# A change to a kernel

A Trainium2 kernel in Tile. Each change is traced through the code before it is run; then its result is given, and at the end why.

## The inputs

From the reference program:

~~~python
D_MODEL = 1024
BATCH = 1
SEQ = 256
DEPTH = 4
N_MIXERS = 3
BLOCK = 128
N_BUCKETS = 32
MAX_DISTANCE = 128
N_BIAS_CH = 16
DA_HEADS = 8
DA_QK_DIM = 64
DA_V_DIM = 2 * DA_QK_DIM
SB_HEADS = 16
SB_DIM = D_MODEL // SB_HEADS
SW_Q_HEADS = 16
SW_KV_HEADS = 4
SW_DIM = 64
SW_WINDOW = 128
D_FF = 2752
CONV_W = 3
EPS = 1e-6
NEG = -1e30
N_A = (DEPTH + 2) // 3
N_B = (DEPTH + 1) // 3
N_C = DEPTH // 3
DEPTH_2 = 1
D_MIX = D_MODEL
N_ATTN_HEADS = 8
ATTN_HEAD_DIM = 64
D_ATTN = N_ATTN_HEADS * ATTN_HEAD_DIM
D_POOL = D_MIX - D_ATTN
POOL_WINDOWS = (2, 4, 8, 16)
N_POOL_GROUPS = len(POOL_WINDOWS)
POOL_GROUP_DIM = D_POOL // N_POOL_GROUPS
D_IN = 3 * D_ATTN + D_POOL
MOBA_BLOCK = 256
MOBA_TOPK = 3
Q_CHUNK = 32
N_MEM = 256
XA_HEADS = 4
XA_HEAD_DIM = D_MODEL // XA_HEADS
D_FF_2 = 2816
MACARON_WEIGHT = 0.5
RMS_EPS = 1e-6
_drawn_inputs = setup_inputs
def setup_inputs(seed=0):
    out = dict(first_inputs(seed))
    for name, value in second_inputs(seed + 1).items():
        if name != "x":
            out[name + "_2"] = value
    return out
def setup_inputs(seed=0):
    import zlib
    import numpy as np
    out = dict(_drawn_inputs(seed))
    spreads = {}
    factors = {'sw_sinks': 4.658}
    for name, (base, spread) in spreads.items():
        noise = np.random.default_rng([zlib.crc32(name.encode()), seed]).standard_normal(out[name].shape)
        drawn = base * np.exp(spread * noise) if base else spread * noise
        out[name] = __import__('jax').numpy.asarray(drawn.astype(out[name].dtype))
    for name, factor in factors.items():
        out[name] = (out[name] * factor).astype(out[name].dtype)
    return out
~~~

## The kernel

This version passes the check below. Parts that the changes do not touch are left out, as marked.

~~~python
import math
from contextlib import ExitStack, contextmanager
import numpy as np
import concourse.bacc as bacc
import concourse.bass as bass
import concourse.tile as tile
from concourse import bass_utils, mybir
F32 = mybir.dt.float32
F32R = mybir.dt.float32r
AF = mybir.ActivationFunctionType
OP = mybir.AluOpType
AX = mybir.AxisListType
PSUM = bass.MemoryType.PSUM
DRAM = bass.MemoryType.DRAM
P = 128
T = 256
D = 1024
KT = 8
DEPTH = 4
D_FF = 2752
D_FF2 = 2816
NEG = -1e30
EPS = 1e-6
N_UNITS = 564
N_CHUNKS = N_UNITS // 2
PLAN = [
# ... lines 27 to 34 left out
MIX_PLAN = dict(steps=(7, 13, 9, 7, 19, 1), last=(6, 17, 9, 10, 2, 7), norm="VVVV")
R_WAIT = (0, 4)
AHEAD = (3, 4, 4, 4)
XA_STEPS = (0, 13, 3, 6)
PACE = dict(mix=13, xa=8, ffn2=3)
NORM_AT = (24, 12, 16, 11)
V_AT = (6, 5, 4, 6)
POST_AT = (4, 3)
LAG = (9, 7, 8, 9)
WARM = 12
DIRECT_LAG = 7
GAINS = (
    ["attn_norm%d" % i for i in range(DEPTH)] + ["ffn_norm%d" % i for i in range(DEPTH)]
    + ["final_norm", "ffn1_pre_g_2", "ffn1_post_g_2", "mix_pre_g_2", "mix_post_g_2", "xa_pre_g_2",
       "mem_g_2", "xa_post_g_2", "ffn2_pre_g_2", "ffn2_post_g_2"]
)
GAIN_COL = {n: KT * i for i, n in enumerate(GAINS)}
SUBLN_COL = KT * len(GAINS)
PSCALE_COL = SUBLN_COL + 2
SINK_COL = PSCALE_COL + 4
CONV_COL = SINK_COL + 32
N_UP = 43
N_VEC = CONV_COL + DEPTH * 4 * N_UP
SW_HEADS = []
for _p in range(2):
    for _r in range(4):
        SW_HEADS.append((8 * _p + _r, 8 * _p + 4 + _r))
def up_cols(i):
    if i < 21:
        return [np.arange(128 * i, 128 * i + 128), np.arange(D_FF + 128 * i, D_FF + 128 * i + 128)]
    a = np.arange(128 * 21, D_FF)
    return [np.concatenate([a, D_FF + a])]
def t5_bucket(dist):
    d = np.maximum(dist, 0)
    large = 16 + (np.log(np.maximum(d, 1).astype(np.float32) / 16) / math.log(8.0) * 16).astype(np.int32)
    return np.where(d < 16, d, np.minimum(large, 31))
class Act:
    def __init__(self, hl, stacked=None):
        self.hl, self.h, self.l, self.done, self.stacked = hl, hl[:, 0], hl[:, 1], set(), stacked
class Net:
    def __init__(self, tc, ctx, A):
# ... lines 76 to 80 left out
        pool = lambda n, b, **k: ctx.enter_context(tc.tile_pool(name=n, bufs=b, **k))
        self.const = pool("const", 1)
        self.res = pool("res", 1)
        self.stage = pool("stage", 4)
        self.wsp = pool("wsp", 5)
        self.tmp = pool("tmp", 2)
        self.pu = pool("pu", 3, space=PSUM)
        self.psd = pool("psd", 5, space=PSUM)
# ... lines 89 to 99 left out
        self.bt_bufs = 3
        self.lag = LAG[0]
        self.v_at = 5
    def dma_to(self, c):
        while self.n_dma <= min(c, N_CHUNKS - 1):
            i = self.n_dma
            t = self.stage.tile([P, 2048], F32, tag="stage", name="stage")
# ... lines 107 to 113 left out
            else:
                n = 2 if i == 1 else 1
                for q in range(n):
                    qs = slice(q * 2048 // n, (q + 1) * 2048 // n)
                    self.nc.sync.dma_start(out=t[:, qs], in_=self.A["w"][i, :, qs])
                    if i == 1 and q == 0:
                        self.nc.sync.dma_start(out=self.x[:, 6:8], in_=self.A["xT"][:, 6:8])
            self.chunks[i] = t
            self.n_dma += 1
    def split_to(self, u):
        while self.n_split <= min(u, N_UNITS - 1):
            self.dma_to(self.n_split // 2 + 3)
            gen = self.split_next(1024, self.lag)
            self.spawn(gen, next(gen))
    def split_next(self, step, lag=0):
        nc = self.nc
        i = self.n_split
        src = self.chunks[i // 2][:, (i % 2) * 1024:(i % 2) * 1024 + 1024]
        hi = self.wsp.tile([P, 1024], F32R, tag="whi", name="whi")
        lo = self.wsp.tile([P, 1024], F32R, tag="wlo", name="wlo")
# ... lines 134 to 142 left out
    def take(self, n=1):
        u, o = divmod(self.pos, 8)
        assert o + n <= 8
        if o <= 4 < o + n or o == 4:
            self.split_to(u + self.AHEAD)
            self.wunits.pop(u - 1, None)
        self.pos += n
        hi, lo = self.wunits[u]
        return hi[:, o * 128:(o + n) * 128], lo[:, o * 128:(o + n) * 128]
    def wblock(self, name, idx, rows, cols):
        self.rec.append((name, idx, rows, cols))
        return self.take(1)
    def mm(self, out, lhsT, rhs, start, stop):
        self.nc.tensor.matmul(out, lhsT, rhs, start=start, stop=stop, skip_group_check=True)
    def fm(self, specs, act, kts, first=True, last=True, rows=None, wide=False):
        ah, al = act.h, act.l
        for kt in kts:
            rw = rows[kt] if rows is not None else np.arange(128 * kt, 128 * kt + 128)
            while kt not in act.done:
                self.tick(act)
            for out, name, idx, cols, clear in specs:
                hi, lo = self.wblock(name, idx, rw, cols)
                start, stop = first and clear and kt == kts[0], last and kt == kts[-1]
                if wide:
                    if kt == act.stacked:
                        self.mm(out[:, 0], hi, ah[:, kt], start, False)
                        self.mm(out[:, 0], lo, al[:, kt], False, stop)
                    else:
                        self.mm(out, hi, act.hl[:, :, kt], start, False)
                        self.mm(out[:, 0], lo, ah[:, kt], False, stop)
                else:
                    self.mm(out, hi, ah[:, kt], start, False)
                    self.mm(out, hi, al[:, kt], False, False)
                    self.mm(out, lo, ah[:, kt], False, stop)
                self.tick()
    def tm(self, outs, name, idx, cols, act):
        ah, al = act.h, act.l
        n = len(cols) // 128
        shared = n == 2
        for kt in range(KT):
# ... lines 183 to 191 left out
            self.tick()
    def spawn(self, gen, delay=0, act=None):
        self.side.append([self.pos + delay, gen, act])
    def tick(self, force=False):
        for item in list(self.side):
            if item in self.side and (force is True or item[0] <= self.pos or force and item[2] is force):
                try:
                    item[0] = self.pos + next(item[1])
                except StopIteration:
                    self.side.remove(item)
    def drain(self):
        while self.side:
            self.tick(True)
    def ubank(self):
        return self.pu.tile([P, 512], F32, tag="u", name="u")
    def sbank(self):
        return self.psd.tile([P, 512], F32, tag="s", name="s")
    def gain(self, name, j):
        c = GAIN_COL[name] + j
        return self.vec[:, c:c + 1]
    def pin(self):
        self.nc.scalar.preload_act_table_set("natural_log_exp_and_others")
    def zero(self, out):
        rows, n = out.shape[0], out.shape[-1]
        src = self.ones[P - rows:, 0:1].to_broadcast([rows, n])
        self.nc.scalar.activation(out, src, AF.Copy, scale=0.0)
    def exp_ln(self, out, in_, func, **kw):
        self.nc.scalar.activation(out, in_, func, **kw)
    def silu(self, out, in_):
        self.nc.scalar.activation(out, in_, AF.Silu)
    def new_act(self, tag="xt", pool=None):
        pool = pool or self.res
        return Act(pool.tile([P, 2, KT, T], F32R, tag=tag, name=tag))
    def scaled_split(self, act, j, src, gcol):
        nc = self.nc
        h, l = act.h, act.l
        act.done.add(j)
        nc.scalar.activation(h[:, j], src, AF.Copy, scale=gcol)
        nc.vector.scalar_tensor_tensor(l[:, j], src, gcol, h[:, j].bitcast(F32), op0=OP.mult, op1=OP.subtract)
    def sumsq(self, j, src, n=KT, scale=None, key="ss", late=False):
        nc = self.nc
        kw = {} if scale is None else {"scale": scale}
        if j == 0:
            self.acc[key] = self.tmp.tile([P, T], F32, tag="acc" + key, name="acc" + key, bufs=1)
            nc.scalar.activation(self.acc[key], src, AF.Square, **kw)
            return lambda: None
        sq = self.tmp.tile([P, T], F32, tag="sq", name="sq")
# ... lines 239 to 243 left out
        def add():
            nc.vector.tensor_tensor(self.acc[key], self.acc[key], sq, OP.add)
            self.summed[key] = j + 1
        return add
    def ones_sum(self, acc):
        ps = self.sbank()
        self.mm(ps[:, :T], self.ones, acc, True, self.late is None)
        if self.late is not None:
            self.mm(ps[:, :T], self.ones, self.late, False, True)
            self.late = None
        return ps[:, :T]
    def rsqrt_of(self, out, src, scale):
        nc = self.nc
        ln = self.tmp.tile([P, T], F32, tag="ln", name="ln", bufs=1)[:, 0:out.shape[-1]]
        self.exp_ln(ln, src, AF.Ln, scale=scale, bias=self.eps)
        self.exp_ln(out, ln, AF.Exp, scale=-0.5)
    def norm_r(self, key="ss"):
        r = self.tmp.tile([P, T], F32, tag="r", name="r")
        if key == "direct":
            self.rsqrt_of(r, self.total, 1.0 / D)
            return r
        assert self.summed.pop(key) == KT
        self.rsqrt_of(r, self.ones_sum(self.acc[key]), 1.0 / D)
        return r
    def start_norm(self, f=None, tok=False, delay=10, wait=0):
        self.r = self.rq = self.rtok = None
        def gen():
            while self.summed.get("ss") != KT:
                yield 1
            yield wait
            self.r = self.norm_r()
            if f is not None:
                self.rq = self.tmp.tile([P, T], F32, tag="rq", name="rq", bufs=1)
                self.nc.scalar.activation(self.rq, self.r, AF.Copy, scale=f)
            yield 8
            if tok:
                self.rtok = self.tok_r(self.r)
        self.spawn(gen(), delay)
    def start_direct(self):
        self.r = None
        def gen():
            while self.total is None:
                yield 1
            self.r = self.norm_r("direct")
        self.spawn(gen(), 8)
    def tok_r(self, r):
        ps = self.sbank()
        for t in range(2):
            self.nc.tensor.transpose(ps[:, 128 * t:128 * t + 128], r[:, 128 * t:128 * t + 128], self.ident)
        rt = self.tmp.tile([P, 2], F32, tag="rtok", name="rtok")
        self.nc.vector.tensor_copy(rt, ps[:, 0:T].rearrange("p (t c) -> p t c", t=2)[:, :, 0])
        return rt
    def feed(self, act, j, g, split=True):
        nc, src, gcol = self.nc, self.x[:, j], self.gain(g, j)
        nc.scalar.activation(act.h[:, j], src, AF.Copy, scale=gcol)
        add = self.sumsq(j, src)
        def low():
            nc.vector.scalar_tensor_tensor(act.l[:, j], src, gcol, act.h[:, j].bitcast(F32), op0=OP.mult,
                                           op1=OP.subtract)
            act.done.add(j)
            add()
            yield 0
        self.spawn(low(), 1, act)
    def out_proj(self, name, idx, act, rows, evac, order=tuple(range(KT))):
        cols = [np.arange(128 * c, 128 * c + 128) for c in range(KT)]
        banks = [self.ubank() for _ in range(3)]
        at = lambda c: banks[c // 2][:, (c % 2) * T:(c % 2) * T + T]
        def step(cs, i):
            self.fm([(at(c), name, idx, cols[c], c % 2 == 0) for c in cs], act, order[i:i + 1], i == 0, i == KT - 1,
                    rows=rows)
# ... lines 314 to 325 left out
    def residual_evac(self, act, g):
        def evac(c, ps):
            self.nc.vector.tensor_tensor(self.x[:, c], self.x[:, c], ps, OP.add)
            self.feed(act, c, g)
        return evac
    def copy(self, e, out, in_):
        if e == "A":
            self.nc.scalar.activation(out, in_, AF.Copy)
        else:
            self.nc.vector.tensor_copy(out, in_)
    def q_parts(self, pool, ps):
        q = self.scaled(pool, ps, self.rq, "q", 2)
        plan = self.plan
        qs = pool.tile([P, 2, T], F32R, tag="qs", name="qs")
        def gen():
            self.copy(plan["q_hi"], qs, q.unsqueeze(1).to_broadcast([P, 2, T]))
            yield plan["q"][1]
            for j in range(2):
                own, other = slice(64 * j, 64 * j + 64), slice(64 - 64 * j, 128 - 64 * j)
                nc = self.nc
                nc.vector.tensor_tensor(qs[other, j], q[own], qs[own, j].bitcast(F32), OP.subtract)
            self.made[id(qs)] = qs
        self.spawn(gen(), plan["q"][0])
        return qs
    def k_parts(self, pool, ps, tag="", bufs=2):
        k = self.scaled(pool, ps, self.r, "k", 2)
        plan = self.plan
        ks = pool.tile([P, 2, T], F32R, tag="ks" + tag, name="ks" + tag, bufs=bufs)
        kl = self.klow[self.n_klow % len(self.klow)]
        self.n_klow += 1
        def gen():
            self.copy(plan["k_hi"], ks, k.unsqueeze(1).to_broadcast([P, 2, T]))
            yield plan["k"][1]
            for j in range(2):
                own, other = slice(64 * j, 64 * j + 64), slice(64 - 64 * j, 128 - 64 * j)
                self.nc.vector.tensor_tensor(kl[own, j], k[own], ks[own, j].bitcast(F32), OP.subtract)
                self.copy(plan["k_lo"][j], ks[other, j], ks[own, j])
            self.made[id(ks)] = ks
        self.spawn(gen(), plan["k"][0])
        return ks, kl
    def parts_made(self, q, k):
        while id(q) not in self.made or id(k[0]) not in self.made:
            yield 1
    def head_product(self, out, j, q, queries, k, keys, keys_first=False):
        own = slice(64 * j, 64 * j + 64)
        if isinstance(k, tuple):
            ks, kl = k
            parts = [(q[:, j, queries], ks[:, j, keys]), (q[:, j, queries], kl[:, j, keys])]
        else:
            parts = [(q[own, queries], k[own, keys])]
        for n, (a, b) in enumerate(parts):
            if keys_first:
                a, b = b, a
            self.mm(out, a, b, n == 0, n == len(parts) - 1)
    def scores(self, pool, qT, kT, khalf, bt, init):
        nc = self.nc
        s = pool.tile([P, 2, 384], F32, tag="s", name="s")
        mx = pool.tile([P, 4], F32, tag="mx", name="mx")
# ... lines 384 to 394 left out
        nm = pool.tile([P, 4], F32, tag="nm", name="nm")
        sm = pool.tile([P, 4], F32, tag="sm", name="sm")
# ... lines 397 to 404 left out
    def transposed(self, pool, a, ps):
        for i, o in ((0, 0), (1, 128), (2, 256)):
            self.nc.tensor.transpose(ps[:, o:o + 128], a[:, o:o + 128], self.ident)
    def load_bias(self, pool, kind, chans):
        bt = pool.tile([P, 2, 256], F32, tag="bt", name="bt", bufs=self.bt_bufs)
        c0, c1 = chans
        if kind == "alibi":
            self.nc.sync.dma_start(out=bt, in_=self.A["alibi"][c0:c0 + 2].rearrange("h p c -> p h c"))
            return bt
        src = self.bt_d[kind]
        src = src[c0:c1 + 1:c1 - c0]
        self.nc.sync.dma_start(out=bt, in_=src.rearrange("h p c -> p h c"))
        return bt
    def da_head(self, pool, oT, h, slot, q, k, vget):
# ... lines 419 to 426 left out
        rs = pool.tile([P, 4], F32, tag="rs", name="rs")
        nc.vector.reciprocal(rs, sm)
        nc.vector.tensor_scalar(rs[:, 2:4], rs[:, 2:4], self.nlam[:, slot:slot + 1], None, op0=OP.mult)
        a = pool.tile([P, 384], F32, tag="a", name="a")
# ... lines 431 to 439 left out
        aT = pool.tile([P, 384], F32, tag="aT", name="aT")
# ... lines 441 to 449 left out
        sq = pool.tile([P, T], F32, tag="osq", name="osq")
# ... lines 451 to 455 left out
        ro = pool.tile([P, T], F32, tag="ro", name="ro")
        self.rsqrt_of(ro, ss, 1.0 / 128)
        yield steps[7]
        f = pool.tile([P, T], F32, tag="of", name="of")
# ... lines 460 to 465 left out
    def sb_block(self, pool, oT, b, q, k, vget):
        nc = self.nc
        steps = self.plan["last" if b == 7 else "steps"][1:]
        zm = pool.tile([P, 2, 384], F32, tag="s", name="zm")
        e = pool.tile([P, 2, 384], F32, tag="e", name="e")
        sp = pool.tile([P, 2, 384], F32, tag="sp", name="sp")
        sh = pool.tile([P, 2, 384], F32R, tag="sh", name="sh")
        sl = pool.tile([P, 2, 384], F32R, tag="sl", name="sl")
# ... lines 474 to 480 left out
        self.exp_ln(e, e, AF.Exp, scale=-1.0)
        self.exp_ln(e, e, AF.Ln, bias=1.0)
# ... lines 483 to 489 left out
        aT = pool.tile([P, 2, 384], F32, tag="aT2", name="aT2")
# ... lines 491 to 503 left out
    def pv_pair(self, oT, b, aT, vv, heads, wait):
        v, vo = vv
        po = self.sbank()
        for t, qs, ks in ((0, slice(0, 256), slice(0, 256)), (1, slice(128, 256), slice(256, 384))):
            for j in range(2):
                vs = slice(vo + 64 * heads[j], vo + 64 * heads[j] + 64)
                self.mm(po[64 * j:64 * j + 64, qs], v[:, t, vs], aT[:, j, ks], t == 0, t == 1)
        nc = self.nc
        nc.scalar.activation(oT.h[:, b], po[:, 0:T], AF.Copy)
        yield wait
        nc.vector.tensor_tensor(oT.l[:, b], po[:, 0:T], oT.h[:, b].bitcast(F32), OP.subtract)
        oT.done.add(b)
    def sm_block(self, pool, oT, b, q, k, vget, sinks, nxt, last):
# ... lines 517 to 527 left out
        if sinks is not None:
            es = pool.tile([P, 4], F32, tag="es", name="es")
# ... lines 530 to 534 left out
        rs = pool.tile([P, 4], F32, tag="rs", name="rs")
# ... lines 536 to 545 left out
        aT = pool.tile([P, 2, 384], F32, tag="aT2", name="aT2")
# ... lines 547 to 556 left out
    def scaled(self, pool, ps, r, tag, bufs=4):
        t = pool.tile([P, T], F32, tag=tag, name=tag, bufs=bufs)
        self.scaled_ins = self.nc.vector.tensor_tensor(t, ps, r, OP.mult).ins
        return t
    def v_unit(self, vs, i, pool, name, idx, c0, xt, bufs=2):
        bank = self.ubank()
        outs = [bank[:, 0:256], bank[:, 256:512]]
        self.tm(outs, name, idx, np.arange(c0, c0 + 256), xt)
        v = pool.tile([P, 2, 256], F32, tag="v", name="v", bufs=bufs)
        for t in range(2):
            self.nc.scalar.activation(v[:, t], outs[t], AF.Copy, scale=self.rtok[:, t:t + 1])
        def ready():
            vs[i] = v
            yield 0
        self.spawn(ready(), self.v_at)
    def wide_unit(self, bank, name, idx, cols, act, kts=tuple(range(KT)), rows=None):
        out = bank.rearrange("p (a t) -> p a t", a=2)
        self.fm([(out, name, idx, cols, True)], act, kts, rows=rows, wide=True)
        return out
    def unit(self, name, idx, cols, act, kts=tuple(range(KT)), rows=None):
        u = self.ubank()
        self.fm([(u[:, :T], name, idx, cols, True)], act, kts, rows=rows)
        return u[:, :T]
    def units(self, name, idx, cols, act, kts=tuple(range(KT)), rows=None):
        us = [self.ubank()[:, :T] for _ in cols]
        self.fm([(u, name, idx, c, True) for u, c in zip(us, cols)], act, kts, rows=rows)
        return us
    def attn_layer(self, layer, xt):
        nc = self.nc
        mixer, slot = layer % 3, layer // 3
        self.plan = PLAN[layer]
        self.v_at = V_AT[layer]
        self.lag = LAG[layer]
        self.AHEAD = AHEAD[layer]
        with ExitStack() as st:
            pool = st.enter_context(self.tc.tile_pool(name="attn%d" % layer, bufs=2))
            oT = self.new_act("o", st.enter_context(self.tc.tile_pool(name="attno%d" % layer, bufs=1)))
            name = ("da_w_qkv", "sb_w_qkv", "sw_w_qkv")[mixer]
            blk = lambda c: np.arange(c, c + 128)
            self.start_norm(0.125, True, NORM_AT[layer])
            if layer == 0:
                self.spawn(self.small_constants(), 30)
            vs = {}
            rows = None
            if mixer == 2:
                self.bts = {b: self.load_bias(pool, 1, SW_HEADS[b]) for b in range(2)}
                vget = lambda b: vs.get(0) and (vs[0], 128 * (b // 4))
                def nxt(b):
                    if b + 2 < 8:
                        self.bts[b + 2] = self.load_bias(pool, 1, SW_HEADS[b + 2])
                def block(b, ps):
                    q = self.q_parts(pool, ps)
                    sk = self.vec[:, SINK_COL + 4 * b:SINK_COL + 4 * b + 4]
                    plan = self.plan["last" if b == 7 else "steps"]
                    self.spawn(self.sm_block(pool, oT, b, q, kk[b // 4], vget, sk, nxt, b == 7), plan[0], oT)
                rows = [np.concatenate([np.arange(64 * h, 64 * h + 64) for h in SW_HEADS[b]]) for b in range(8)]
                k0, k1, q0 = self.units(name, slot, [blk(D), blk(D + 128), rows[0]], xt)
                kk = [self.k_parts(pool, k, str(i), 1) for i, k in enumerate((k0, k1))]
                block(0, q0)
                self.v_unit(vs, 0, pool, name, slot, D + 256, xt)
                for b in range(1, 8):
                    block(b, self.unit(name, slot, rows[b], xt))
            else:
                vget = lambda h: vs.get(h // 2) and (vs[h // 2], 128 * (h % 2))
                if layer == 0:
                    self.bts = {}
                    self.spawn(self.bias_tables(pool), 2)
                    banks = [self.ubank(), self.ubank()]
                    self.tm(banks, name, slot, np.arange(2 * D, 2 * D + 512), xt)
                    def first_v():
                        v = pool.tile([P, 2, 512], F32, tag="v0", name="v0", bufs=1)
                        for t in range(2):
                            nc.scalar.activation(v[:, t], banks[t], AF.Copy, scale=self.rtok[:, t:t + 1])
                        vs.update({i: v[:, :, 256 * i:256 * i + 256] for i in range(2)})
                        yield 0
                    self.spawn(first_v(), 11)
                elif mixer == 0:
                    self.bts = {h: self.load_bias(pool, 0, (2 * h, 2 * h + 1)) for h in range(2)}
                for h in range(8):
                    cols = [blk(128 * h), blk(D + 128 * h)]
                    if h == 0 and layer == 0:
                        b = self.ubank()
                        q, k = b[:, :T], b[:, T:]
                        self.fm([(q, name, slot, cols[0], True), (k, name, slot, cols[1], False)], xt, range(KT))
                        q, k = self.q_parts(pool, q), self.k_parts(pool, k)
                    elif h == 0:
                        q, k = self.units(name, slot, cols, xt)
                        q, k = self.q_parts(pool, q), self.k_parts(pool, k)
# ... lines 645 to 647 left out
                    head = self.da_head(pool, oT, h, slot, q, k, vget) if mixer == 0 else self.sb_block(
                        pool, oT, h, q, k, vget)
                    self.spawn(head, self.plan["last" if h == 7 else "steps"][0], oT)
                    if h // 2 not in vs and h in (0, 2, 4, 7):
                        self.v_unit(vs, h // 2, pool, name, slot, 2 * D + 128 * (h // 2 * 2), xt, 3)
            xf = self.new_act()
            self.out_proj("w_o", layer, oT, rows, self.residual_evac(xf, "ffn_norm%d" % layer))
        return xf
    def ffn_layer(self, layer, xf, nxt):
        nc = self.nc
        name = "ffn_w_up"
        cv = lambda i, part, tap: self.vec[:, CONV_COL + ((layer * 4 + tap) * N_UP + 2 * i + part):][:, 0:1]
        with ExitStack() as st:
            pool = st.enter_context(self.tc.tile_pool(name="ffn%d" % layer, bufs=2))
            gp = st.enter_context(self.tc.tile_pool(name="ffng%d" % layer, bufs=1))
            ga = Act(gp.tile([P, 2, 22, T], F32R, tag="ghl", name="ghl"), 21)
            gh, gl = ga.h, ga.l
            gz = gl[:, 21]
            self.zero(gz[64:])
            ub = [gp.tile([P, 2, 258], F32, tag="ub%d" % i, name="ub%d" % i) for i in range(3)]
            for t in ub:
                nc.gpsimd.memset(t[:, :, 0:2], 0.0)
            self.lag = 6
            self.AHEAD = 4
            self.start_norm(delay=27)
            order = [0, 21] + list(range(1, 21))
            lead = [up_cols(0), up_cols(21)]
            banks = [self.ubank(), self.ubank()]
            def gate(n, i, bank):
                np_ = len(up_cols(i))
                m = P if np_ == 2 else 64
                while self.r is None:
                    yield 1
                u = ub[n % 3]
                nc.vector.tensor_tensor(
                    u[:, 0:np_, 2:258], bank[:, 0:np_ * T].rearrange("p (a t) -> p a t", t=T),
                    self.r.unsqueeze(1).to_broadcast([P, np_, T]), OP.mult)
                yield 2
                y = pool.tile([P, 2, T], F32, tag="y", name="y")
                for p in range(np_):
                    nc.scalar.activation(y[:, p], u[:, p, 2:258], AF.Identity, scale=cv(i, p, 2), bias=cv(i, p, 3))
                def taps(p):
                    for tap in (1, 0):
                        nc.vector.scalar_tensor_tensor(y[:, p], u[:, p, tap:tap + T], cv(i, p, tap), y[:, p],
                                                       op0=OP.mult, op1=OP.add)
                yield 2
                taps(0)
                yield 1
                gs = pool.tile([P, T], F32, tag="gs", name="gs")
                self.silu(gs[:m], y[:m, 0])
                if np_ == 2:
                    taps(1)
                yield 4
                g = pool.tile([P, T], F32, tag="g", name="g")
                if np_ == 2:
                    nc.vector.tensor_tensor(g, gs, y[:, 1], OP.mult)
                else:
                    nc.scalar.activation(g[:64], y[64:128, 0], AF.Copy)
                    nc.vector.tensor_tensor(g[:64], gs[:64], g[:64], OP.mult)
                nc.scalar.activation(gh[:m, i], g[:m], AF.Copy)
                if np_ == 1:
                    nc.scalar.activation(gz[:64], g[:64], AF.Copy)
                if n == 21:
                    self.pin()
                yield 4
                low = gl[:, i] if np_ == 2 else gh[64:, i]
                nc.vector.tensor_tensor(low, g[:m], gh[:m, i].bitcast(F32), OP.subtract)
                ga.done.add(i)
            def start(n, i, bank, delay=0):
                gen = gate(n, i, bank)
                self.spawn(gen, delay or next(gen), ga)
            self.fm([(b[:, p * T:p * T + T], name, layer, cols, p == 0)
                     for b, parts in zip(banks, lead) for p, cols in enumerate(parts)], xf, range(KT))
            for n, i in enumerate(order):
                if n >= 2:
                    bank = self.ubank()
                    for p, cols in enumerate(up_cols(i)):
                        self.fm([(bank[:, p * T:p * T + T], name, layer, cols, True)], xf, range(KT))
                    start(n, i, bank)
                else:
                    start(n, i, banks[n], 8 * n)
            xn = self.new_act()
            rows = [np.arange(128 * kt, 128 * kt + 128) for kt in range(21)]
            rows.append(np.tile(np.arange(128 * 21, D_FF), 2))
            def after(c, ps):
                for n in range(2):
                    nc.vector.tensor_tensor(self.x[:, c], self.x[:, c], ps[:, n], OP.add)
                nxt(xn, c)
            self.down("ffn_w_down", layer, ga, order, after, rows)
            self.lag = 4
        return xn
    def down(self, name, idx, act, order, after, rows=None):
        cols = [np.arange(128 * c, 128 * c + 128) for c in range(KT)]
        outs = [self.ubank().rearrange("p (a t) -> p a t", a=2) for _ in range(2)]
        self.fm([(out, name, idx, c, True) for out, c in zip(outs, cols)], act, order, rows=rows, wide=True)
        for c in range(2):
            after(c, outs[c])
        for c in range(2, KT):
            after(c, self.wide_unit(self.ubank(), name, idx, cols[c], act, order, rows))
    def swiglu(self, tag, xt, rget, down):
        nc = self.nc
        with ExitStack() as st:
            pool = st.enter_context(self.tc.tile_pool(name=tag, bufs=2))
            gp = st.enter_context(self.tc.tile_pool(name=tag + "g", bufs=1))
            ga = Act(gp.tile([P, 2, 22, T], F32R, tag="ghl", name="ghl"))
            gh, gl = ga.h, ga.l
            self.lag = 6
            rget()
            names = ["%s_%s_2" % (tag, w) for w in ("w_gate", "w_up")]
            blk = lambda i: np.arange(128 * i, 128 * i + 128)
            pair = lambda: [b.rearrange("p (a t) -> p a t", a=2) for b in (self.ubank(), self.sbank())]
            def gate(i, outs):
                u = pool.tile([P, 2, T], F32, tag="u", name="u")
                for p in range(2):
                    nc.scalar.activation(u[:, p], outs[p][:, 1], AF.Copy)
                yield 1
                for p in range(2):
                    nc.vector.tensor_tensor(u[:, p], outs[p][:, 0], u[:, p], OP.add)
                while self.r is None:
                    yield 1
                nc.vector.tensor_tensor(u, u, self.r.unsqueeze(1).to_broadcast([P, 2, T]), OP.mult)
                yield 3
                gs = pool.tile([P, T], F32, tag="gs", name="gs")
                self.silu(gs, u[:, 0])
                yield 3
                g = pool.tile([P, T], F32, tag="g", name="g")
                nc.vector.tensor_tensor(g, gs, u[:, 1], OP.mult)
                nc.scalar.activation(gh[:, i], g, AF.Copy)
                if i == 21:
                    self.pin()
                yield 3
                nc.vector.tensor_tensor(gl[:, i], g, gh[:, i].bitcast(F32), OP.subtract)
                ga.done.add(i)
            lead = [pair(), pair()]
            self.fm([(lead[i][p], names[p], 0, blk(i), True) for i in range(2) for p in range(2)], xt, range(KT),
                    wide=True)
            for i in range(22):
                if i < 2:
                    self.spawn(gate(i, lead[i]), 7 * i, ga)
                else:
                    outs = pair()
                    for p in range(2):
                        self.fm([(outs[p], names[p], 0, blk(i), True)], xt, range(KT), wide=True)
                    gen = gate(i, outs)
                    self.spawn(gen, next(gen), ga)
            down(ga)
            self.lag = 4
    def wide_evac(self, evac):
        def after(c, ps):
            t = self.tmp.tile([P, T], F32, tag="ln", name="ln", bufs=1)
            self.nc.scalar.activation(t, ps[:, 1], AF.Copy)
            self.nc.vector.tensor_tensor(t, ps[:, 0], t, OP.add)
            evac(c, t)
        return after
    def post_evac(self, gcol, late=False):
        def after(c, ps):
            add = self.sumsq(c, ps, key="post", late=late)
            self.nc.scalar.activation(self.f[:, c], ps, AF.Copy, scale=gcol(c))
            add()
        return after
    def post_apply(self, act, g, pace, direct=False):
        nc = self.nc
        if direct:
            total = self.sbank()[:, 0:T]
            warm = self.sbank()
        r = self.norm_r("post")
        if direct:
            for _ in range(WARM):
                self.mm(warm[:, 0:P], self.ones_r, self.ones_r, True, True)
        yield 2
        def apply(c):
            nc.vector.tensor_tensor(self.f[:, c], self.f[:, c], r, OP.mult)
            nc.vector.tensor_tensor(self.x[:, c], self.x[:, c], self.f[:, c], OP.add)
# ... lines 821 to 829 left out
    def direct_feed(self, act, c, g, total):
        nc = self.nc
        self.scaled_split(act, c, self.x[:, c], self.gain(g, c))
        sq = self.tmp.tile([P, T], F32, tag="sq", name="sq")
        nc.scalar.activation(sq, self.x[:, c], AF.Square)
        def add():
            self.mm(total, self.ones, sq, c == 0, c == KT - 1)
            if c == KT - 1:
                self.total = total
            yield 0
        self.spawn(add(), DIRECT_LAG)
# ... lines 841 to 853 left out
    def finish(self, act, out):
        nc = self.nc
        y = self.x.rearrange("p c t -> p (c t)").rearrange("p (t d) -> p t d", t=2)
        ss = self.fp.tile([P, 2, 2], F32, tag="fss", name="fss")
        st = self.fp.tile([P, 2], F32, tag="fst", name="fst")
        ah, al = act.h, act.l
        name = "ffn2_w_down_2"
        def product(bank, t, kt, parts):
            hi, lo = parts
            ts = slice(128 * t, 128 * t + 128)
            self.mm(bank, ah[:, kt, ts], hi, kt == 0, False)
            self.mm(bank, al[:, kt, ts], hi, False, False)
            self.mm(bank, ah[:, kt, ts], lo, False, kt == 21)
        def evac(bank, t, h):
            sq = self.fp.tile([P, 512], F32, tag="fsq", name="fsq")
            nc.scalar.activation(sq, bank, AF.Square, accum_out=ss[:, t, h:h + 1])
            if h == 1:
                r = st[:, t:t + 1]
                nc.vector.tensor_tensor(r, ss[:, t, 0:1], ss[:, t, 1:2], OP.add)
                self.rsqrt_of(r, r, 1.0 / D)
            cs = slice(512 * h, 512 * h + 512)
            nc.vector.scalar_tensor_tensor(y[:, t, cs], bank, 0.5, self.grow[:, cs], op0=OP.mult, op1=OP.mult)
        def last(t):
            r = st[:, t:t + 1]
            a, x = y[:, t], self.xk[:, t]
            nc.scalar.activation(a[:, 0:256], a[:, 0:256], AF.Copy, scale=r)
            nc.gpsimd.tensor_tensor(a[:, 0:256], a[:, 0:256], x[:, 0:256], OP.add)
            for c0, c1 in ((256, 640), (640, 1024)):
                nc.vector.scalar_tensor_tensor(a[:, c0:c1], a[:, c0:c1], r, x[:, c0:c1], op0=OP.mult, op1=OP.add)
                nc.sync.dma_start(out=out[t, :, c0:c1], in_=a[:, c0:c1])
            (nc.scalar if t else nc.sync).dma_start(out=out[t, :, 0:256], in_=a[:, 0:256])
# ... lines 885 to 911 left out
                    def rmem():
                        self.rmem = self.norm_r("mem")
                        yield 6
                        self.rmtok = self.tok_r(self.rmem)
# ... lines 916 to 926 left out
    def pool_group(self, pool, oT, g, ps):
        nc = self.nc
        p = pool.tile([P, 272], F32, tag="pp", name="pp")
        nc.gpsimd.memset(p[:, 0:16], 0.0)
        nc.vector.tensor_tensor(p[:, 16:272], ps, self.r, OP.mult)
        ic = pool.tile([P, T], F32, tag="ic", name="ic", bufs=1)
# ... lines 933 to 935 left out
        for i in range(g + 1):
            sh = 1 << i
            dst = pool.tile([P, 272], F32, tag="ps%d" % (i % 2), name="ps%d" % (i % 2), bufs=1)
# ... lines 939 to 941 left out
        d = pool.tile([P, T], F32, tag="pd", name="pd", bufs=1)
# ... lines 943 to 955 left out
        def nxt(b):
            if b + 2 < 4:
                self.bts[b + 2] = self.load_bias(pool, "alibi", (2 * b + 4, 2 * b + 5))
# ... lines 959 to 973 left out
    def xa_head(self, pool, oT, h, q):
# ... lines 975 to 980 left out
        mx = pool.tile([P, 4], F32, tag="mx", name="mx")
        sm = pool.tile([P, 4], F32, tag="sm", name="sm")
        rs = pool.tile([P, 4], F32, tag="rs", name="rs")
        s = pool.tile([P, 2, 256], F32, tag="s", name="s")
# ... lines 985 to 994 left out
        for kt in range(2):
# ... lines 996 to 998 left out
        aT = pool.tile([P, 2, 256], F32, tag="aT2", name="aT2")
# ... lines 1000 to 1012 left out
    def xa(self, xt, pool, oT):
        blk = lambda n: np.arange(128 * n, 128 * n + 128)
        for h in range(4):
            ps = self.units("xa_wq_2", 0, [blk(2 * h), blk(2 * h + 1)], xt)
            q = [self.scaled(pool, p, self.rq, "q", 5) for p in ps]
            self.spawn(self.xa_head(pool, oT, h, q), XA_STEPS[0], oT)
    def prelude(self, small):
        nc, A, c = self.nc, self.A, self.const
        tile_ = lambda n, s, d=F32: c.tile(s, d, name=n)
        self.x = self.res.tile([P, KT, T], F32, name="x")
        self.vec = tile_("vec", [P, N_VEC])
        self.oh = small.tile([32, 400], F32, name="oh")
        self.mk = small.tile([16, 2, 384], F32, name="mk")
        self.rv = small.tile([16, 2, 384], F32, name="rv")
        self.lamt = small.tile([64, 4, 2], F32, name="lamt")
        self.lprod = small.tile([64, 4], F32, name="lprod")
        self.tri = small.tile([P, P], F32, name="tri")
# ... lines 1030 to 1067 left out
    def bias_rows(self, pb):
        nc = self.nc
        self.rows_d = self.dram.tile([2, 16, 384], F32, name="rows_d")
        self.bt_d = self.dram.tile([2, 16, P, 256], F32, name="bt_d")
        nc.vector.tensor_tensor(self.rv[:, 0], pb[:16, 0:384], self.mk[:, 0], OP.add)
        nc.sync.dma_start(out=self.rows_d[0], in_=self.rv[:, 0])
        self.dma_to(3)
        self.toeplitz(0, 0, 4)
    def bias_tables(self, pool):
        self.bts[0] = self.load_bias(pool, 0, (0, 1))
        yield 16
        self.bts[1] = self.load_bias(pool, 0, (2, 3))
        self.toeplitz(0, 4, 8)
        yield 24
        self.toeplitz(0, 8, 16)
    def window_rows(self):
        self.nc.vector.tensor_tensor(self.rv[:, 1], self.rv[:, 0], self.mk[:, 1], OP.add)
        self.nc.sync.dma_start(out=self.rows_d[1], in_=self.rv[:, 1])
        self.toeplitz(1, 0, 16)
    def toeplitz(self, n, c0, c1):
        first = self.rows_d[n, c0]
        src = bass.AP(tensor=first.tensor, offset=first.offset + 127, ap=[[384, c1 - c0], [-1, P], [1, 256]])
        self.nc.sync.dma_start(out=self.bt_d[n, c0:c1], in_=src)
    def small_constants(self):
# ... lines 1092 to 1097 left out
        ls = self.tmp.tile([P, 4], F32, tag="ls", name="ls", bufs=1)
# ... lines 1099 to 1121 left out
    def final_feed(self, act, j):
        x = self.x[:, j]
        self.scaled_split(act, j, x, self.gfin[:, j:j + 1])
        self.sumsq(j, x)()
        self.sumsq(j, x, scale=self.gain("final_norm", j), key="fin")()
    def start_final(self):
        self.r = None
        self.spawn(self.final_r(), 10)
    def final_r(self):
# ... lines 1131 to 1133 left out
        t = self.tmp.tile([P, T], F32, tag="fin", name="fin", bufs=1)
        nc.vector.tensor_tensor(t, ss, r, OP.mult)
        nc.vector.tensor_tensor(t, t, r, OP.mult)
        rr = self.tmp.tile([P, T], F32, tag="rr", name="rr", bufs=1)
# ... lines 1138 to 1144 left out
    def run(self, out):
        with self.tc.manual_schedule(), ExitStack() as low:
            pool = low.enter_context(self.tc.tile_pool(name="low", bufs=1))
            self.klow = [pool.tile([P, 2, T], F32R, name="klow%d" % i) for i in range(2)]
            self.n_klow = 0
            with self.tc.tile_pool(name="small", bufs=1) as small:
                xt = self.prelude(small)
                xf = self.attn_layer(0, xt)
            self.body(xf, out, low)
    def body(self, xf, out, low):
        nc = self.nc
        def nxt_of(layer):
            if layer + 1 < DEPTH:
                return lambda act, c: self.feed(act, c, "attn_norm%d" % (layer + 1))
            return self.final_feed
        xt = self.ffn_layer(0, xf, nxt_of(0))
        for layer in range(1, DEPTH):
# ... lines 1162 to 1164 left out
        with ExitStack() as st:
            b2 = st.enter_context(self.tc.tile_pool(name="b2", bufs=1))
            self.f = b2.tile([P, KT, T], F32, name="f")
            mp = st.enter_context(self.tc.tile_pool(name="mt", bufs=1))
            self.mt = self.new_act("mt", mp)
            def load_mem():
                ms = {}
                for j in range(KT + 1):
                    if j < KT:
                        ms[j] = mp.tile([P, T], F32, tag="mem", name="mem", bufs=2)
                        nc.gpsimd.dma_start(out=ms[j], in_=self.A["memT"][:, j])
                    yield 12
                    if j:
                        m = ms.pop(j - 1)
                        self.scaled_split(self.mt, j - 1, m, self.gain("mem_g_2", j - 1))
                        self.sumsq(j - 1, m, key="mem")()
                    yield 4
# ... lines 1182 to 1185 left out
            with ExitStack() as s2:
                kv = s2.enter_context(self.tc.tile_pool(name="kv", bufs=1))
                self.mK = kv.tile([P, KT, T], F32, name="mK")
                self.mV = kv.tile([P, 2, D], F32, name="mV")
                xm = self.new_act()
                self.spawn(self.post_apply(xm, "mix_pre_g_2", PACE["mix"]), POST_AT[0], xm)
                self.start_norm(0.125, True, wait=R_WAIT[0])
                self.mem_units(0, 8)
                oT = self.new_act("o", kv)
                with self.tc.tile_pool(name="mix", bufs=2) as pool:
# ... lines 1196 to 1203 left out
                with self.tc.tile_pool(name="xa", bufs=2) as pool:
# ... lines 1205 to 1209 left out
            self.fp = st.enter_context(self.tc.tile_pool(name="fin", bufs=1))
            self.grow = self.fp.tile([P, D], F32, name="grow")
# ... lines 1212 to 1237 left out
def feature_major(a):
    return np.ascontiguousarray(a.reshape(T, KT, P).transpose(2, 1, 0))
def kernel(**inputs):
# ... lines 1241 to 1256 left out
    for layer in range(DEPTH):
# ... lines 1258 to 1269 left out
    A = {}
    for n, a in arrays.items():
        A[n] = nc.dram_tensor(n, a.shape, F32, kind="ExternalInput").ap()
    A["w"] = nc.dram_tensor("w", (N_CHUNKS, P, 2048), F32, kind="ExternalInput").ap()
    out = nc.dram_tensor("out", (2, P, D), F32, kind="ExternalOutput").ap()
# ... lines 1275 to 1278 left out
    for n, (name, idx, rows, cols) in enumerate(net.rec):
        c, o = divmod(n, 16)
        src = inputs[name][idx]
        part = src[rows] if rows[-1] - rows[0] != 127 else src[rows[0]:rows[0] + 128]
# ... lines 1283 to 1288 left out
~~~

## The check

Each version is built for the chip and then run in the instruction-level simulator with its race detector on. The run must end, and the outputs must be finite and agree with the reference within bounds. A version can fail by a data race, a semaphore race, a deadlock, NaN or inf, wrong values, a read of memory that it has not written, or a refusal by the build. The simulator fills memory that was never written with NaN and refuses most reads of bytes that still belong to an earlier tile. Tile gives a tile its slot at its first write; tiles of one tag take their slots in the order in which the code first writes them, while other ready work may be reordered; a deadlock over slots is found when the kernel is built.

## Change 1, to the kernel above

~~~diff
--- before.py
+++ after.py
@@ -42,6 +42,12 @@
 POST_AT = (4, 3)
 LAG = (9, 7, 8, 9)
 WARM = 12
+SWITCH = 30
+FFN_NORM = (6, 2, 4)
+WIDE = ((1,) * 22, (0,) * 22)
+FFN_STEPS = (2, 2, 2, 1, 4, 4, 0)
+FFN_LAG = 6
+FFN_R = 27
 DIRECT_LAG = 7
 GAINS = (
     ["attn_norm%d" % i for i in range(DEPTH)] + ["ffn_norm%d" % i for i in range(DEPTH)]
@@ -667,38 +673,47 @@
             ub = [gp.tile([P, 2, 258], F32, tag="ub%d" % i, name="ub%d" % i) for i in range(3)]
             for t in ub:
                 nc.gpsimd.memset(t[:, :, 0:2], 0.0)
-            self.lag = 6
+            self.lag = FFN_LAG
             self.AHEAD = 4
-            self.start_norm(delay=27)
+            self.start_norm(delay=FFN_R)
             order = [0, 21] + list(range(1, 21))
             lead = [up_cols(0), up_cols(21)]
-            banks = [self.ubank(), self.ubank()]
-            def gate(n, i, bank):
+            bank = lambda p: self.ubank() if p else self.sbank()
+            ys = {}
+            def part(n, i, p, out):
                 np_ = len(up_cols(i))
                 m = P if np_ == 2 else 64
-                while self.r is None:
-                    yield 1
                 u = ub[n % 3]
-                nc.vector.tensor_tensor(
-                    u[:, 0:np_, 2:258], bank[:, 0:np_ * T].rearrange("p (a t) -> p a t", t=T),
-                    self.r.unsqueeze(1).to_broadcast([P, np_, T]), OP.mult)
-                yield 2
-                y = pool.tile([P, 2, T], F32, tag="y", name="y")
-                for p in range(np_):
-                    nc.scalar.activation(y[:, p], u[:, p, 2:258], AF.Identity, scale=cv(i, p, 2), bias=cv(i, p, 3))
-                def taps(p):
-                    for tap in (1, 0):
-                        nc.vector.scalar_tensor_tensor(y[:, p], u[:, p, tap:tap + T], cv(i, p, tap), y[:, p],
-                                                       op0=OP.mult, op1=OP.add)
-                yield 2
-                taps(0)
-                yield 1
-                gs = pool.tile([P, T], F32, tag="gs", name="gs")
-                self.silu(gs[:m], y[:m, 0])
-                if np_ == 2:
-                    taps(1)
-                yield 4
-                g = pool.tile([P, T], F32, tag="g", name="g")
+                wide = len(out.shape) == 3
+                if n <= SWITCH:
+                    while self.r is None:
+                        yield 1
+                    nc.vector.tensor_tensor(u[:, p, 2:258], out, self.r, OP.mult)
+                elif wide:
+                    nc.scalar.activation(u[:, p, 2:258], out[:, 1], AF.Copy)
+                    yield FFN_STEPS[0]
+                    nc.vector.tensor_tensor(u[:, p, 2:258], out[:, 0], u[:, p, 2:258], OP.add)
+                else:
+                    nc.scalar.activation(u[:, p, 2:258], out, AF.Copy)
+                yield FFN_STEPS[1]
+                if p == 0:
+                    ys[n] = pool.tile([P, 2, T], F32, tag="y", name="y", bufs=3)
+                y = ys[n][:, p]
+                nc.scalar.activation(y, u[:, p, 2:258], AF.Identity, scale=cv(i, p, 2), bias=cv(i, p, 3))
+                yield FFN_STEPS[2]
+                for tap in (1, 0):
+                    nc.vector.scalar_tensor_tensor(y, u[:, p, tap:tap + T], cv(i, p, tap), y, op0=OP.mult, op1=OP.add)
+                    if tap:
+                        yield FFN_STEPS[6]
+                if p == 0:
+                    yield FFN_STEPS[3]
+                    gs = ys[n, "s"] = pool.tile([P, T], F32, tag="gs", name="gs", bufs=3)
+                    self.silu(gs[:m], y[:m])
+                if p < np_ - 1:
+                    return
+                yield FFN_STEPS[4]
+                gs, y = ys.pop((n, "s")), ys.pop(n)
+                g = pool.tile([P, T], F32, tag="g", name="g", bufs=3)
                 if np_ == 2:
                     nc.vector.tensor_tensor(g, gs, y[:, 1], OP.mult)
                 else:
@@ -709,23 +724,43 @@
                     nc.scalar.activation(gz[:64], g[:64], AF.Copy)
                 if n == 21:
                     self.pin()
-                yield 4
+                yield FFN_STEPS[5]
                 low = gl[:, i] if np_ == 2 else gh[64:, i]
                 nc.vector.tensor_tensor(low, g[:m], gh[:m, i].bitcast(F32), OP.subtract)
                 ga.done.add(i)
-            def start(n, i, bank, delay=0):
-                gen = gate(n, i, bank)
+            def start(n, i, p, out, delay=0):
+                gen = part(n, i, p, out)
                 self.spawn(gen, delay or next(gen), ga)
-            self.fm([(b[:, p * T:p * T + T], name, layer, cols, p == 0)
-                     for b, parts in zip(banks, lead) for p, cols in enumerate(parts)], xf, range(KT))
+            xs = self.new_act("xs", gp)
+            def normed_input():
+                while self.r is None:
+                    yield 1
+                yield FFN_NORM[0]
+                for kt in range(KT):
+                    g = self.gain("ffn_norm%d" % layer, kt)
+                    xr = self.tmp.tile([P, T], F32, tag="rq", name="xr", bufs=1)
+                    nc.vector.tensor_tensor(xr, self.x[:, kt], self.r, OP.mult)
+                    nc.scalar.activation(xs.h[:, kt], xr, AF.Copy, scale=g)
+                    yield FFN_NORM[1]
+                    nc.vector.scalar_tensor_tensor(xs.l[:, kt], xr, g, xs.h[:, kt].bitcast(F32), op0=OP.mult,
+                                                   op1=OP.subtract)
+                    xs.done.add(kt)
+                    del xr
+                    yield FFN_NORM[2]
+            self.spawn(normed_input(), 30, xs)
+            outs = [[bank(p)[:, 0:T] for p in range(len(parts))] for parts in lead]
+            self.fm([(o, name, layer, cols, True) for os, parts in zip(outs, lead) for o, cols in zip(os, parts)],
+                    xf, range(KT))
             for n, i in enumerate(order):
-                if n >= 2:
-                    bank = self.ubank()
-                    for p, cols in enumerate(up_cols(i)):
-                        self.fm([(bank[:, p * T:p * T + T], name, layer, cols, True)], xf, range(KT))
-                    start(n, i, bank)
-                else:
-                    start(n, i, banks[n], 8 * n)
+                for p, cols in enumerate(up_cols(i)):
+                    if n < 2:
+                        start(n, i, p, outs[n].pop(0), 8 * n + 3 * p)
+                        continue
+                    wide = n > SWITCH and WIDE[p][n]
+                    o = bank(p)
+                    o = o.rearrange("p (a t) -> p a t", a=2) if wide else o[:, 0:T]
+                    self.fm([(o, name, layer, cols, True)], xs if n > SWITCH else xf, range(KT), wide=wide)
+                    start(n, i, p, o)
             xn = self.new_act()
             rows = [np.arange(128 * kt, 128 * kt + 128) for kt in range(21)]
             rows.append(np.tile(np.arange(128 * 21, D_FF), 2))
~~~

### Trace

1. The diff, in order.
 - New constants: `SWITCH = 30`, `FFN_NORM`, `WIDE`, `FFN_STEPS = (2,2,2,1,4,4,0)`, `FFN_LAG = 6`, `FFN_R = 27`.
 - `self.lag` and the `start_norm` delay are now named, with the same values 6 and 27.
 - `banks` goes. `bank(p)` gives `sbank` (tag s, 5 PSUM banks) for p=0 and `ubank` (tag u, 3 banks) for p=1.
 - `gate(n, i, bank)` becomes `part(n, i, p, out)`, one generator per half. `ys` passes the tiles y and gs between halves; y, gs and g get `bufs=3`.
 - The last yield is `FFN_STEPS[5]`; `start` takes p and out.
 - New tile `xs` (F32R [128,2,8,256]) in `gp`, filled by `normed_input` through tile `xr` (tag rq, pool tmp).
 - The lead products and the main loop go one output per bank.

2. Which branches run? `order` has 22 entries, so n goes 0..21 and `n > SWITCH` is never true. `wide = n > SWITCH and WIDE[p][n]` is False, and `xs if n > SWITCH else xf` is xf. Every `out` is `o[:, 0:T]`, two-dimensional, and the generator takes `n <= SWITCH`: wait for `self.r`, then multiply. The wide and plain-copy paths are dead. `xs` is written and read back only by its own low-part subtraction.

3. Weight stream. The lead `fm` lists (0,p0), (0,p1), (21,p0) per kt, which is the old order. Later items do p0 then p1 over `range(KT)`, also as before. `self.rec` and the 564-unit count keep their content, and `take` and `split_to` see the same positions.

4. PSUM groups. Before, the lead halves shared a bank, with `p == 0` as clear. Now each output has its own bank and clear=True, so start is set at kt=0. The Trainium skill's PSUM page says a start clears the written-bits of the whole bank in the quadrants written; with one group per bank nothing else is cleared. Each is 256 fp32 columns, half a bank.

5. Can the halves meet out of order? Take pos 0 at the start of the lead. `start_norm` is due at 27, and the lead ends at pos 24. For n=0, p0 has delay 0, so `delay or next(gen)` runs it at once: r is None, due at 25. p1 is due at 27, and n=1 (i=21) at 32. At 27 the norm generator finds the sum complete and yields `wait` = 0; p0 and p1 yield 1. At 28 the norm, earlier in `side`, makes r, then p0 and p1 multiply, both due at 30. At 30 p0 runs first and sets `ys[0]`; p1 then reads `ys[n][:, p]`. At 32 both do tap 1 and yield 0; at 33 tap 0. p0 yields 1 and writes gs at 34; p1 yields 4 and pops at 37. The key `(0,"s")` exists by then.

6. Forced ticks advance every item one step. After tap 0, p0's next step is the silu and p1's next step is the pop. They have equal step counts, and p0 stands earlier in `side`, so the silu is still first.

7. A middle trip, n=10: let p0's `fm` end at X. `next(gen)` multiplies at X, ACT runs at X+2, taps at X+4 and X+5, silu at X+6. p1 starts at X+8, after all of these. The last trip, n=21 (i=20), has the same spacing; `self.pin()` falls only in its p1, after its own p0 silu and the earlier ones. The final `fm` in `down` then forces ga items until `ga.done` holds each kt.

8. The odd block, i=21: np_ = 1, m = 64. Is y the right shape in both uses? Inside, `y = ys[n][:, p]` is [128,256], so `y[:m]` is fine. After the pop `y` is the whole [128,2,256] tile, so `y[64:128, 0]` and, for np_=2, `y[:, 1]` index properly. `if p < np_ - 1` is 0 < 0, so it continues to the gate. y's second half is unwritten there, but nothing reads it.

9. `ub` reuse. n=0's last tap is at 33. n=3 writes `ub[0]` after its p0 `fm`, at pos 24+16+8 = 48. Reads are therefore emitted before the overwriting multiply, and Tile orders the WAR. p0 and p1 write separate halves, columns 2..257; columns 0..1 come from the gpsimd memset.

10. Can slots deadlock? Tag s: the lead takes 2, n=2 a third, the norm's `ones_sum` at 28 a fourth, n=3 a fifth at 40. n=4's p0 at 56 needs one of these back; the readers of n=0's bank and of the `ones_sum` bank were emitted at 28. Tag u: n=0, 2, 3 take three; n=4's p1 at 64 wants n=0's, read at 28. Every wanted slot has its last reader already in the program. `down` takes its banks after all these `fm`s; n=21's p1 reads its bank in `next(gen)` before that.

11. Do Python references such as the leftover `o` hold a slot? The old code kept `banks` (two of three u banks) alive through the whole layer, yet `down` needed two more. References therefore cannot be what holds slots, and `o` and `outs` do not matter.

12. y, gs and g, three slots each: n=3's y is made at about pos 50, when n=0 has finished (37 plus one tick). Each tile is written in the line after its `tile()` call, so the order of first writes is the order of the calls.

13. `normed_input`: due 30 after its spawn, when r exists. `xr` shares tag rq (bufs=1, same [P,T]) with `self.rq`, which `start_norm` has set to None; the attention readers of rq were emitted before this layer, since `out_proj` needs `oT.done`. Per kt: DVE writes xr, ACT writes xs.h with a [P,1] scale, DVE writes xs.l. The next kt's xr waits only on those, already emitted. Who writes x meanwhile? `after` in `down`, some 300 positions later; `normed_input` needs about 30+6+48. r present means all eight sums are in, hence all x chunks. The first xs.h read follows its write.

14. Operand legality: `tensor_tensor(u, out, self.r)` has one PSUM input, within the limit. ACT and DVE already write F32R tiles through the same calls elsewhere. Nothing new runs on GpSimd.

15. Space. Growth is xs 16 KiB, y 2, gs 1, g 1: 20 KiB. Printed parts in this layer: stage 32, wsp 40, x and xt 24, vec 870·4 B = 3.4, tmp about 12, klow 4, ghl 44, ub about 6, y/gs/g 12, xs 16: about 194 KiB, plus constants in `__init__` and `prelude`, partly left out. The Trainium skill gives about 208 KiB usable. The margin is some 14 KiB before small unseen constants. As a cross-check, swiglu holds f 8, mt 16, mem 2, ghl 44, u/gs/g 8 = 78 KiB over the common base; this layer now holds 78, plus klow 4 if still open. The total cannot be formed exactly, but no overflow shows.

16. Values: per half the arithmetic is unchanged: (psum·r), Identity with scale and bias, taps 1 and 0, silu, product, split. Only the emission order differs.

17. Weighing. No certain fault appears. The remaining possible one is a build refusal for space through `xs`, judged unlikely by step 15. The riskiest new access is p1's `ys[n][:, p]` and `ys.pop((n, "s"))`, closed by the order in `side` and by `start(n, i, p, outs[n].pop(0), 8 * n + 3 * p)`. The forecast is that the version will pass.

Verdict before the run: it passes the check (chance of passing: 84 in 100).

### Result

The version passed the check.

## Why change 1 passed

A near version deadlocked:

~~~text
DeadlockException: Deadlock detected!
Tile y_1932 (needed by I-1933, InstActivation from kernel.py::702) is waiting for a slot of tag 'y' (without tag= or offset=, a tile's tag is its name) of pool 'ffn0' (bufs=2); all of that tag's slots are held by y_1905, y_1929.
Tile stage_2041 (needed by I-2042, InstDMACopy from kernel.py::124) is waiting for a slot of tag 'stage' (without tag= or offset=, a tile's tag is its name) of pool 'stage' (bufs=4); all of that tag's slots are held by stage_1737, stage_1797, stage_1857, stage_1945.
If the tiles on a line above must be live at the same time, raise bufs= for their tag or give some of them another tag.
[cut]
~~~

From that version to this one:

~~~diff
--- before.py
+++ after.py
@@ -698,5 +698,5 @@
                 yield FFN_STEPS[1]
                 if p == 0:
-                    ys[n] = pool.tile([P, 2, T], F32, tag="y", name="y")
+                    ys[n] = pool.tile([P, 2, T], F32, tag="y", name="y", bufs=3)
                 y = ys[n][:, p]
                 nc.scalar.activation(y, u[:, p, 2:258], AF.Identity, scale=cv(i, p, 2), bias=cv(i, p, 3))
@@ -708,5 +708,5 @@
                 if p == 0:
                     yield FFN_STEPS[3]
-                    gs = ys[n, "s"] = pool.tile([P, T], F32, tag="gs", name="gs")
+                    gs = ys[n, "s"] = pool.tile([P, T], F32, tag="gs", name="gs", bufs=3)
                     self.silu(gs[:m], y[:m])
                 if p < np_ - 1:
@@ -714,5 +714,5 @@
                 yield FFN_STEPS[4]
                 gs, y = ys.pop((n, "s")), ys.pop(n)
-                g = pool.tile([P, T], F32, tag="g", name="g")
+                g = pool.tile([P, T], F32, tag="g", name="g", bufs=3)
                 if np_ == 2:
                     nc.vector.tensor_tensor(g, gs, y[:, 1], OP.mult)
~~~

The tight place is the lead, where three blocks hold a `y` tile at once. Taking position 0 at the start of the lead:

- n=0 makes `y` at 30 and last reads it in the product with `y[:, 1]` at 37.
- n=1 is due at 32 (`8 * n + 3 * p`), multiplies then, and makes `y` at 34.
- n=2's first half ends its `fm` at 24+8 = 32 and makes `y` at 34, after n=1's.

With two slots n=2 must wait for n=0's, whose last reader is emitted three positions later, behind the waiting write. The near message fits: `y_1932`, needed by an `InstActivation`, with both slots held by `y_1905` and `y_1929`; these are likely n=2, 0 and 1. The blocked `stage_2041` likely follows from it.

`bufs=3` on `y` gives n=2 its own slot. n=3 makes `y` at 50, after 37. The deciding rule, from the message and the code: a slot frees only when its tile's last access has finished, and that access must not be held behind the write that waits, by its data or by the fixed order of an engine under `manual_schedule`.

By the same count, `gs` and `g` would fit two slots (not run). In the earlier kernel two `y` slots sufficed because n=2's `gate` began after both halves, at 40, with `y` at 42.

On a chip. No chip run of this version is shown, and a pass in the simulator leaves that open.

The trace in hindsight. The forecast was right. Step 12 decided it, with step 5's positions: n=3's `y` at 50 reuses n=0's slot after its last read at 37. It never counts the overlap of n=0, 1 and 2 at 34, which is why three slots are needed.

Step 12 is false in "n=0 has finished (37 plus one tick)": `yield FFN_STEPS[5]` is 4, so the low-part subtraction comes at 41, still before 50. Step 6 is too broad in "Forced ticks advance every item one step": that holds for `tick(True)`, while `tick(act)` moves only that act's items and those already due. Both halves are spawned with `ga`, so its conclusion stands.

Step 15 rested on constants partly left out; the pass settles that the build found space.

To carry over. When a generator is split so that a later block's first half can start earlier, count the live tiles of each tag at the lead-in, where delayed blocks bunch up, and compare that count with `bufs`; the steady-state spacing does not show it.
